# A change to a kernel

A Trainium2 kernel in Tile for eight cores. Each change is traced through the code before it is run; then its result is given, and at the end why.

## The inputs

From the reference program:

~~~python
D_MODEL = 1024
BATCH = 1
SEQ = 256
DEPTH = 1
DEC_BATCH = 1
DEC_SEQ = 1024
PAST_LEN = 256
GRID_W = 64
NA_HEADS = 8
NA_HEAD_DIM = D_MODEL // 16
NA_WIDTH = NA_HEADS * NA_HEAD_DIM
NA_KH = 8
NA_KW = 16
POOL_WINDOWS = (2, 4, 8, 16)
POOL_GROUPS = 4
POOL_WIDTH = D_MODEL // 4
POOL_GROUP_DIM = POOL_WIDTH // POOL_GROUPS
CONV_WIDTH = D_MODEL // 4
CONV_K = 31
N_BRANCH = 3
N_IN = 3 * NA_WIDTH + POOL_WIDTH + 2 * CONV_WIDTH + N_BRANCH * D_MODEL
FFN_HIDDEN = ((8 * D_MODEL + 3 * 256 - 1) // (3 * 256)) * 256
N_MOD = 6
EPS = 1e-6
NEG_INF = -1e30
kernel_name = "hybrid_na_pool_conv_prefix_dit_step"
_drawn_inputs = setup_float32
def setup_float32(seed: int = 0) -> dict:
    key = jax.random.key(0)
    ks = jax.random.split(key, 32)
    def nrm(k, shape, scale):
        return scale * jax.random.normal(k, shape, jnp.float32)
    D = D_MODEL
    kv_shape = (DEC_BATCH, DEPTH, PAST_LEN, NA_HEADS, NA_HEAD_DIM)
    return {
        "x_prompt": nrm(ks[0], (BATCH, SEQ, D), 1.0),
        "x_sample": nrm(ks[1], (DEC_BATCH, DEC_SEQ, D), 1.0),
        "cache_k": nrm(ks[2], kv_shape, 1.0),
        "cache_v": nrm(ks[3], kv_shape, 1.0),
        "c": nrm(ks[4], (DEC_BATCH, D), 1.0),
        "c_ctx": nrm(ks[5], (D,), 1.0),
        "w_mod": nrm(ks[6], (DEPTH, D, N_MOD * D), 0.5 * D ** -0.5),
        "b_mod": nrm(ks[7], (DEPTH, N_MOD * D), 0.02),
        "norm1_g": 1.0 + nrm(ks[8], (DEPTH, D), 0.05),
        "norm2_g": 1.0 + nrm(ks[9], (DEPTH, D), 0.05),
        "w_in": nrm(ks[10], (DEPTH, D, N_IN), D ** -0.5),
        "b_gate": nrm(ks[11], (DEPTH, N_BRANCH * D), 0.02),
        "rpb": nrm(ks[12], (DEPTH, NA_HEADS, 2 * NA_KH - 1, 2 * NA_KW - 1), 0.1),
        "w_oa": nrm(ks[13], (DEPTH, NA_WIDTH, D), NA_WIDTH ** -0.5),
        "w_pool": nrm(ks[14], (DEPTH, POOL_GROUPS, POOL_GROUP_DIM, POOL_GROUP_DIM), POOL_GROUP_DIM ** -0.5),
        "pool_scale": 1.0 + nrm(ks[15], (DEPTH, POOL_WIDTH), 0.05),
        "w_ob": nrm(ks[16], (DEPTH, POOL_WIDTH, D), POOL_WIDTH ** -0.5),
        "w_dw": nrm(ks[17], (DEPTH, CONV_K, CONV_WIDTH), CONV_K ** -0.5),
        "b_dw": nrm(ks[18], (DEPTH, CONV_WIDTH), 0.02),
        "conv_norm_g": 1.0 + nrm(ks[19], (DEPTH, CONV_WIDTH), 0.05),
        "conv_norm_b": nrm(ks[20], (DEPTH, CONV_WIDTH), 0.02),
        "w_oc": nrm(ks[21], (DEPTH, CONV_WIDTH, D), CONV_WIDTH ** -0.5),
        "w_out": nrm(ks[22], (DEPTH, D, D), D ** -0.5),
        "w_gu": nrm(ks[23], (DEPTH, D, 2 * FFN_HIDDEN), D ** -0.5),
        "w_down": nrm(ks[24], (DEPTH, FFN_HIDDEN, D), FFN_HIDDEN ** -0.5),
        "final_g": 1.0 + nrm(ks[25], (D,), 0.05),
    }
def setup_float32(seed=0):
    import zlib
    import numpy as np
    out = dict(_drawn_inputs(seed))
    spreads = {}
    factors = {'cache_k': 6.071,
     'cache_v': 5.044,
     'norm2_g': 3.706,
     'b_gate': 8.0,
     'rpb': 64.0,
     'pool_scale': 7.856,
     'b_dw': 8.0,
     'conv_norm_g': 8.0,
     'conv_norm_b': 33.991}
    for name, (base, spread) in spreads.items():
        noise = np.random.default_rng([zlib.crc32(name.encode()), seed]).standard_normal(out[name].shape)
        drawn = base * np.exp(spread * noise) if base else spread * noise
        out[name] = __import__('jax').numpy.asarray(drawn.astype(out[name].dtype))
    for name, factor in factors.items():
        out[name] = (out[name] * factor).astype(out[name].dtype)
    return out
def setup_inputs():
    return {k: jnp.asarray(v).astype(jnp.bfloat16) for k, v in setup_float32(0).items()}
~~~

## The kernel

This version passes the check below. Parts that the changes do not touch are left out, as marked.

~~~python
import numpy as np
from concourse import bass, mybir
from concourse.masks import make_identity
from concourse.replica_groups import (
    PhysicalAddress,
    get_dma_mask_from_physical,
    logical_to_physical_core_id,
)
from concourse.kernels.custom_comms.mesh import tile_mesh_allgather_device
BF = mybir.dt.bfloat16
F32 = mybir.dt.float32
ALU = mybir.AluOpType
AF = mybir.ActivationFunctionType
AX = mybir.AxisListType
GROUPS = [list(range(8))]
NEG = -1e30
NW = 21
def input_shard_spec():
    eight = ("core_a", "core_b", "hbm")
    return {
        "cache_k": (None, None, None, eight, None),
        "cache_v": (None, None, None, eight, None),
        "rpb": (None, eight, None, None),
    }
# ... lines 25 to 31 left out
    hm = np.ones((8, 128, 2), np.float32)
# ... lines 33 to 43 left out
def kernel(tc, ins, outs):
    nc = tc.nc
    V, S, G, T = nc.vector, nc.scalar, nc.gpsimd, nc.tensor
# ... lines 47 to 51 left out
    rpad_d = nc.dram_tensor("rpad_d", [15, 128], BF)
# ... lines 53 to 56 left out
    PE = mybir.EngineType.PE
    sync_dep = mybir.DependencyInfo(mybir.DependencyClass.Sync, mybir.DependencyReason.DATA)
    with tc.tile_pool(name="c", bufs=1) as cp, \
         tc.tile_pool(name="w", bufs=NW) as wpool, \
         tc.tile_pool(name="t", bufs=2) as tp, \
         tc.tile_pool(name="ps", bufs=1, space=bass.MemoryType.PSUM) as pp, \
         tc.manual_schedule(engines={PE, mybir.EngineType.Activation, mybir.EngineType.DVE, mybir.EngineType.SP}):
        def mm():
            return pp.tile([128, 512], F32, name="mm", tag="mm", bufs=3)
        def mmb():
            return pp.tile([128, 1024], BF, name="mmb", tag="mm", bufs=3)
        def mm2():
            return pp.tile([128, 1024], F32, name="sp", tag="sp", bufs=2)
        issued = []
        def wload(src, shape, after=None):
            t = wpool.tile(shape, BF, name="wt", tag="w")
            d = nc.sync.dma_start(out=t[:], in_=src)
            if len(issued) >= 3:
                tc.add_manual_dep(d.ins, issued[-3].ins.name, sync_dep, reason="queue depth")
            if after is not None:
                tc.add_manual_dep(d.ins, after.ins.name, sync_dep, reason="exchange first")
            issued.append(d)
            return t
        def win_tile(c0, after=None):
            return wload(w_in[:, c0:c0 + 256].rearrange("(k p) n -> p k n", p=128), [128, 8, 256], after)
        def all_to_all(out, src, name):
            with tc.collective(replica_groups=GROUPS, shared_outs=[out], sems=1, stream=name) as cc:
                inc = cc.remote_dma_broadcast_einops(out, src, remote_sem=cc.sems[0], rearrange="R P S F -> S P R F")
                cc.wait_inc(cc.sems[0], inc, acquire=[out])
                return cc.last_trigger
        cT = cp.tile([128, 2, 8], BF, name="cT")
        S.dma_start(out=cT[:, 0, :], in_=ins["c"][0].rearrange("(p j) -> p j", j=8))
        S.dma_start(out=cT[:, 1, :], in_=ins["c_ctx"][:].rearrange("(p j) -> p j", j=8))
        early = cp.tile([128, 8192], BF, name="early", tag="gat2")
        xl, junk, xn = (early[:, 1024 * i:1024 * i + 1024] for i in range(3))
        xnh, xh = (early[0:64, 1024 * i:1024 * i + 1024] for i in (3, 4))
        xnc = early[0:32, 5120:6144]
        hT = early[:, 6144:7936].rearrange("p (k n) -> p k n", k=8)
        wm1 = wload(wmod[:, bass.ds(pid * 256, 256)].rearrange("(p j) n -> p j n", j=8), [128, 8, 256])
        nc.sync.dma_start(out=xl, in_=xs_d[bass.ds(pid * 128, 128), :])
        xc32 = cp.tile([32, 1024], BF, name="xc32")
        nc.sync.dma_start(out=xc32[:], in_=xp_d[bass.ds(pid * 32, 32), :])
        wq = [win_tile(0)]
        for i, (src, off) in enumerate(((xp_d, (pid * 32 + 240) % 256), (xs_d, (pid * 128 + 1008) % 1024),
                                        (xp_d, (pid * 32 + 32) % 256), (xs_d, (pid * 128 + 128) % 1024))):
            nc.sync.dma_start(out=xh[16 * i:16 * i + 16, :], in_=src[bass.ds(off, 16), :])
        idb = cp.tile([128, 128], BF, name="idb")
        make_identity(nc, idb[:])
        mhalf = cp.tile([128, 1], F32, name="mhalf")
        V.memset(mhalf[:], -0.5)
        epsc = cp.tile([128, 1], F32, name="epsc")
        V.memset(epsc[:], 1e-6)
        warm = cp.tile([1, 1], F32, name="warm")
        S.activation(warm[:], epsc[0:1, :], AF.Tanh)
        o256 = cp.tile([128, 128], BF, name="o256")
        V.memset(o256[:], 1.0 / 256)
        o1024 = cp.tile([128, 128], BF, name="o1024")
        V.memset(o1024[:], 1.0 / 1024)
        onef = cp.tile([128, 128], F32, name="onef")
        V.memset(onef[:], 1.0)
        wbd = cp.tile([128, 2, 128], BF, name="wbd")
        V.memset(wbd[:], 0.0)
        rp = cp.tile([15, 128], BF, name="rp")
        V.memset(rp[:], 0.0)
        bb = cp.tile([128, 16, 64], BF, name="bb", tag="bb")
        V.memset(bb[:], 0.0)
        cth = cp.tile([128, 2, 8], F32, name="cth")
        S.activation(cth[:], cT[:], AF.Tanh, scale=0.5)
        vra = cp.tile([56, 128], BF, name="vra")
        S.dma_start(out=vra[0:8, :], in_=ins["norm1_g"][0].rearrange("(a p) -> a p", p=128))
        S.dma_start(out=vra[8:56, :], in_=ins["b_mod"][0].rearrange("(a p) -> a p", p=128))
        sT = cp.tile([128, 2, 8], BF, name="sT")
        V.scalar_tensor_tensor(sT[:], cth[:], 1.0, cT[:], op0=ALU.add, op1=ALU.mult)
        def heat(n):
            w_ = pp.tile([128, 8, 128], BF, name="heat", tag="pt")
            for i in range(n):
                T.transpose(w_[:, i % 8, :], idb[:], idb[:])
        recv = cp.tile([128, 8, 480], BF, name="recv", tag="recv")
        V.memset(recv[64:128, :, :], 0.0)
        heat(32)
        def norm1a(src, n, nm):
            ss = cp.tile([n, 1], F32, name="ss" + nm)
            S.activation(junk[0:n, :], src, AF.Square, accum_out=ss[:])
            return ss
        def norm1(src, dst, n, nm, ss=None):
            ss = norm1a(src, n, nm) if ss is None else ss
            V.tensor_scalar(ss[:], ss[:], 1.0 / 1024, 1e-6, op0=ALU.mult, op1=ALU.add)
            r = cp.tile([n, 1], F32, name="rs" + nm)
            pw_ = G.tensor_tensor(r[:], ss[:], mhalf[0:n, :], op=ALU.pow)
            V.tensor_scalar_mul(dst, src, r[:, 0:1])
            return pw_
        def modcols(wts, nb, name):
            ps = mm()
            for b in range(nb):
                for j in range(8):
                    T.matmul(ps[:, 2 * b:2 * b + 2], wts[b // 2][:, j, 128 * (b % 2):128 * (b % 2) + 128], sT[:, :, j],
                             start=(j == 0), stop=(j == 7))
            m = cp.tile([128, 2 * nb], F32, name=name)
            ev = V.tensor_scalar_mul(m[:], ps[:, 0:2 * nb], 0.5)
            al = cp.tile([128, 8, 2 * nb], F32, name=name + "a")
            tile_mesh_allgather_device(tc, al[:], m[:], "R p f -> S p R f", replica_groups=GROUPS, stream=name)
            return al[:].rearrange("p r (b q) -> p (r b) q", q=2), ev
        def two(v):
            return v.unsqueeze(2).to_broadcast((128, v.shape[1], 2))
        a1, ev1 = modcols([wm1], 2, "m1")
        norm1(xl, xn, 128, "l")
        pwc = norm1(xc32[:], xnc, 32, "c")
        ssh = norm1a(xh, 64, "h")
        vr = cp.tile([110, 128], BF, name="vr")
# ... lines 166 to 171 left out
        vdmas.append(G.dma_start(out=vr[40:102, :], in_=ins["w_dw"][0].rearrange("k (c p) -> (k c) p", p=128)))
        vdmas.append(G.dma_start(out=vr[102:110, :], in_=ins["final_g"][:].rearrange("(a p) -> a p", p=128)))
        for d in vdmas:
            tc.add_manual_dep(d.ins, pwc.ins.name, sync_dep, reason="later")
# ... lines 176 to 178 left out
        vta = cp.tile([128, 56], F32, name="vta")
        V.tensor_copy(vta[:], pva[:, 0:56])
        bmt = vta[:, 8:56]
        B1 = cp.tile([128, 8], F32, name="B1")
        V.scalar_tensor_tensor(B1[:], bmt[:, 8:16], 1.0, vta[:, 0:8], op0=ALU.add, op1=ALU.mult)
        wq.append(win_tile(256 * 1, ev1))
        hm = cp.tile([128, 2], F32, name="hm")
# ... lines 186 to 188 left out
        kcr = cp.tile([128, 2, 64], BF, name="kcr")
        nc.sync.dma_start(out=kcr[:], in_=ins["cache_k"][0, 0, :, 0, :].rearrange("(a p) d -> p a d", p=128))
        wq.append(win_tile(256 * 3))
        nc.sync.dma_start(out=rpad_d[:, :], in_=rp[:])
        neg = cp.tile([128, 192], F32, name="neg")
        nc.sync.dma_start(out=neg[:], in_=neg_d[:, :])
        wq.append(win_tile(256 * 4))
        vc = cp.tile([128, 2, 64], BF, name="vc")
        nc.sync.dma_start(out=vc[:], in_=ins["cache_v"][0, 0, :, 0, :].rearrange("(a p) d -> p a d", p=128))
        wq.append(win_tile(256 * 5))
        wc = {1: win_tile(1536 + 256)}
        skew = bass.AP(tensor=rpad_d[:, :].tensor, offset=0, ap=[[1, 64], [128, 15], [1, 64]])
        nc.sync.dma_start(out=bb[0:64, 0:15, :], in_=skew)
        nc.sync.dma_start(out=bb[64:128, 1:16, :], in_=skew)
        wc[2] = win_tile(1536 + 512)
        phs = []
        for k0 in (0, 4):
            ph = mmb()
            phs.append(ph)
            for k in range(k0, k0 + 4):
                T.transpose(ph[:, (k - k0) * 128:(k - k0) * 128 + 128], xn[:, 128 * k:128 * k + 128], idb[:])
        phc = mmb()
        for k in range(8):
            T.transpose(phc[:, 32 * k:32 * k + 32], xnc[:, 128 * k:128 * k + 128], idb[0:32, 0:32])
        heat(22)
        s1 = cp.tile([128, 8, 2], F32, name="s1")
        A1 = cp.tile([128, 8, 2], F32, name="A1")
        V.tensor_tensor(A1[:], a1[:, 8:16, :], two(vta[:, 0:8]), op=ALU.mult)
        V.tensor_tensor(A1[:], A1[:], two(B1[:]), op=ALU.add)
        V.tensor_tensor(s1[:], a1[:, 0:8, :], two(bmt[:, 0:8]), op=ALU.add)
        for k in range(4):
            a, b = (k, k + 4)
            o = 128 * k
            V.tensor_scalar(hT[:, a, 32:160], phs[0][:, o:o + 128], A1[:, a, 0:1], s1[:, a, 0:1], op0=ALU.mult, op1=ALU.add)
            S.activation(hT[:, b, 32:160], phs[1][:, o:o + 128], AF.Identity, scale=A1[:, b, 0:1], bias=s1[:, b, 0:1])
        hc = cp.tile([128, 8, 32], F32, name="hc", tag="th")
        V.tensor_tensor(hc[:], phc[:, 0:256].rearrange("p (k n) -> p k n", k=8), A1[:, :, 1:2].to_broadcast((128, 8, 32)), op=ALU.mult)
        V.tensor_tensor(hT[:, :, 160:192], hc[:], s1[:, :, 1:2].to_broadcast((128, 8, 32)), op=ALU.add)
        send = cp.tile([64, 8, 480], BF, name="send", tag="send")
        def qkv(t):
            ps = mm()
            pv2 = ps[:, 0:320].rearrange("p (b n) -> p b n", b=2)
            for b in range(2):
                for k in (0, 4, 1, 5, 2, 6, 3, 7):
                    T.matmul(pv2[:, b, :], wq[t][:, k, 128 * b:128 * b + 128], hT[:, k, 32:192], start=(k == 0), stop=(k == 7))
            h0 = 4 * (t % 2)
            o = 160 * (t // 2)
            for h in range(2):
                dst = send[:, h0 + h:h0 + h + 3:2, o:o + 160]
                s_ = pv2[64 * h:64 * h + 64, :, :]
                if t % 2:
                    ev = V.tensor_scalar_mul(dst, s_, 0.125) if t < 2 else V.tensor_copy(dst, s_)
                else:
                    ev = S.mul(dst, s_, 0.125) if t < 2 else S.copy(dst, s_)
            return ev
        norm1(xh, xnh, 64, "h", ssh)
        qkv(0)
        qkv(1)
        qkv(2)
        ph = mmb()
        phv = ph[:, 0:512].rearrange("p (k n) -> p k n", k=8)
        for k in range(8):
            T.transpose(phv[:, k, :], xnh[:, 128 * k:128 * k + 128], idb[0:64, 0:64])
        for i, c in enumerate((0, 16, 192, 208)):
            q = 1 - i % 2
            dst = hT[:, :, c:c + 16]
            V.tensor_tensor(dst, phv[:, :, 16 * i:16 * i + 16], A1[:, :, q:q + 1].to_broadcast((128, 8, 16)), op=ALU.mult)
            V.tensor_tensor(dst, dst, s1[:, :, q:q + 1].to_broadcast((128, 8, 16)), op=ALU.add)
        qkv(3)
        pv = mmb()
        T.transpose(pv[:, 0:110], vr[:, :], idb[0:110, 0:110])
        vt = cp.tile([128, 110], F32, name="vt")
        V.tensor_copy(vt[:], pv[:, 0:110])
        V.tensor_scalar_mul(vt[:, 8:32], vt[:, 8:32], 0.5)
        V.tensor_scalar_mul(vt[:, 34:38], vt[:, 34:38], 0.5)
        V.tensor_scalar_mul(vt[:, 40:102], vt[:, 40:102], 0.5)
        arena = cp.tile([128, 8192], BF, name="arena", tag="gat1")
        dg = arena[:, 0:3968].rearrange("p (k n) -> p k n", k=31)
        gt = arena[:, 4096:7936].rearrange("p (k n) -> p k n", k=24)
        for k0 in range(0, 31, 8):
            n = min(8, 31 - k0)
            G.tensor_tensor(dg[:, k0:k0 + n, :], idb[:].unsqueeze(1).to_broadcast((128, n, 128)),
                            vt[:, 41 + 2 * k0:40 + 2 * (k0 + n):2].unsqueeze(2).to_broadcast((128, n, 128)), op=ALU.mult)
        V.tensor_scalar_mul(hT[:, :, 0:32], hT[:, :, 0:32], hm[:, 0:1])
        V.tensor_scalar_mul(hT[:, :, 192:224], hT[:, :, 192:224], hm[:, 1:2])
        kcT = cp.tile([128, 256], BF, name="kcT")
        V.memset(kcT[64:128, :], 0.0)
        pk = mmb()
        for a in range(2):
            T.transpose(pk[0:64, 128 * a:128 * a + 128], kcr[:, a, :], idb[:])
        V.tensor_copy(kcT[0:64, :], pk[0:64, 0:256])
        qkv(4)
        sent = qkv(5)
        all_to_all(recv[0:64, :, :], send[:], "qkv")
        wc[0] = win_tile(1536, sent)
        gorder = [4, 5, 6, 7, 8, 9, 10, 11, 0, 1, 2, 3]
        wg = {t: win_tile(2304 + 256 * t) for t in gorder[:2]}
        for g in range(4):
            h = g % 2
            nc.sync.dma_start(out=wbd[64 * h:64 * h + 64, g // 2, 64 * h:64 * h + 64], in_=ins["w_pool"][0, g])
        rc = cp.tile([128, 2, 160], F32, name="rc")
        nc.sync.dma_start(out=rc[:], in_=rc_d[bass.ds(pid, 1), :, :, :].rearrange("o p c t -> (o p) c t"))
        wg.update({t: win_tile(2304 + 256 * t) for t in gorder[2:8]})
        wob = wload(ins["w_ob"][0].rearrange("(k p) n -> p k n", p=128), [128, 2, 1024])
        woc = wload(ins["w_oc"][0].rearrange("(k p) n -> p k n", p=128), [128, 2, 1024])
        for t in gorder[8:]:
            wg[t] = win_tile(2304 + 256 * t)
        wm2 = wload(wmod[:, bass.ds(pid * 512 + 2048, 256)].rearrange("(p j) n -> p j n", j=8), [128, 8, 256])
        wm3 = wload(wmod[:, bass.ds(pid * 512 + 2304, 256)].rearrange("(p j) n -> p j n", j=8), [128, 8, 256])
        woa = [wload(ins["w_oa"][0][256 * i:256 * i + 256, :].rearrange("(k p) n -> p k n", p=128), [128, 2, 1024]) for i in range(2)]
        wo = [wload(ins["w_out"][0][:, 256 * t:256 * t + 256].rearrange("(k p) n -> p k n", p=128), [128, 8, 256]) for t in range(4)]
        flip = cp.tile([128, 128], BF, name="flip")
        V.tensor_copy(flip[:], neg[:, 64:192])
        V.tensor_tensor(bb[:], bb[:], neg[:, 0:64].unsqueeze(1).to_broadcast((128, 16, 64)), op=ALU.add)
        bbi = cp.tile([128, 10, 64], BF, name="bbi")
        V.tensor_copy(bbi[:, 0:9, :], bb[:, 3:12, :])
# ... lines 305 to 307 left out
        def proj224(w):
            ps = mm()
            o = ps[:, 0:448].rearrange("p (b n) -> p b n", b=2)
            for b in range(2):
                for k in range(8):
                    T.matmul(o[:, b, :], w[:, k, 128 * b:128 * b + 128], hT[:, k, :], start=(k == 0), stop=(k == 7))
            return o
        segs = ((16, 0, 144), (208, 144, 16), (0, 160, 16), (160, 176, 48))
        ca = proj224(wc[1])
        cg = proj224(wc[2])
        th = cp.tile([128, 2, 224], F32, name="th", tag="th")
        S.activation(th[:], cg, AF.Tanh, scale=0.5)
        hw = cp.tile([128, 2, 224], BF, name="hw")
        for (a, o, n) in segs:
            V.scalar_tensor_tensor(hw[:, :, o:o + n], th[:, :, a:a + n], 1.0, ca[:, :, a:a + n], op0=ALU.add, op1=ALU.mult)
        kvo = cp.tile([32, 1024], BF, name="kvo", tag="kvo")
        def new_kv():
            pkv = mmb()
            for kind in range(2):
                for h in range(8):
                    o = 512 * kind + 64 * h
                    c = 160 * (kind + 1) + 128
                    T.transpose(pkv[0:32, o:o + 64], send[:, h, c:c + 32], idb[0:64, 0:64])
            S.copy(kvo[:], pkv[0:32, :])
        xT = cp.tile([128, 8, 160], BF, name="xT", tag="xT")
        def residual():
            for k0 in (0, 4):
                ph = mmb()
                for k in range(k0, k0 + 4):
                    o = (k - k0) * 160
                    cs = slice(128 * k, 128 * k + 128)
                    T.transpose(ph[:, o:o + 128], xl[:, cs], idb[:])
                    T.transpose(ph[:, o + 128:o + 160], xc32[:, cs], idb[0:32, 0:32])
                S.copy(xT[:, k0:k0 + 4, :].rearrange("p k n -> p (k n)"), ph[:, 0:640])
        def gate(t):
            ps = mm()
            for b in range(2):
                for k in range(8):
                    T.matmul(ps[:, 160 * b:160 * b + 160], wg[t][:, k, 128 * b:128 * b + 128], hT[:, k, 32:192], start=(k == 0), stop=(k == 7))
            for b in range(2):
                i = 2 * t + b
                S.activation(gt[:, i, :], ps[:, 160 * b:160 * b + 160], AF.Tanh, scale=0.5, bias=vt[:, 8 + i:9 + i])
        def pool_mix():
            s2 = cp.tile([128, 2, 224], F32, name="s2")
            G.tensor_tensor(s2[:, :, 0:223], pw[:, :, 0:223], pw[:, :, 1:224], op=ALU.add)
            s4 = cp.tile([128, 2, 224], F32, name="s4")
            G.tensor_tensor(s4[:, :, 0:221], s2[:, :, 0:221], s2[:, :, 2:223], op=ALU.add)
            s8 = cp.tile([128, 224], F32, name="s8")
            G.tensor_tensor(s8[:, 0:217], s4[:, 1, 0:217], s4[:, 1, 4:221], op=ALU.add)
            s16 = cp.tile([128, 224], F32, name="s16")
            G.tensor_tensor(s16[:, 0:209], s8[:, 0:209], s8[:, 8:217], op=ALU.add)
            po_ = cp.tile([128, 2, 160], F32, name="po_")
            for (o, n, c) in ((16, 128, 0), (176, 32, 128)):
                for g, w in enumerate((2, 4, 8, 16)):
                    ph = slice(64 * (g % 2), 64 * (g % 2) + 64)
                    i = o - w // 2
                    s_ = (s2[ph, 0, i:i + n], s4[ph, 0, i:i + n], s8[ph, i:i + n], s16[ph, i:i + n])[g]
                    G.tensor_tensor(po_[ph, g // 2, c:c + n], s_, rc[ph, g // 2, c:c + n], op=ALU.mult)
            pl = cp.tile([128, 2, 160], BF, name="pl")
            for (o, n, c) in ((16, 128, 0), (176, 32, 128)):
                G.tensor_tensor(pl[:, :, c:c + n], po_[:, :, c:c + n], pw[:, :, o:o + n], op=ALU.subtract)
            return pl
        acc = cp.tile([128, 2, 192], F32, name="acc")
        acc2 = cp.tile([128, 192], F32, name="acc2")
        def conv0(ks):
            for k in ks:
                a = acc2[:] if k % 2 else acc[:, 0, :]
                w = vt[:, 40 + 2 * k:41 + 2 * k]
                if k == 0:
                    V.tensor_scalar(a, hw[:, 0, 1:193], w, vt[:, 32:33], op0=ALU.mult, op1=ALU.add)
                elif k == 1:
                    V.tensor_scalar(a, hw[:, 0, 2:194], w, None, op0=ALU.mult)
                else:
                    V.scalar_tensor_tensor(a, hw[:, 0, k + 1:k + 193], w, a, op0=ALU.mult, op1=ALU.add)
                if k == 30:
                    V.tensor_tensor(acc[:, 0, :], acc[:, 0, :], acc2[:], op=ALU.add)
        def conv1():
            ps = mm()
            for k in range(31):
                T.matmul(ps[:, 0:192], dg[:, k, :], hw[:, 1, k + 1:k + 193], start=(k == 0), stop=(k == 30))
            S.activation(acc[:, 1, :], ps[:, 0:192], AF.Identity, bias=vt[:, 33:34])
        vtok = cp.tile([128, 10, 64], BF, name="vtok")
        vcx = cp.tile([128, 3, 256], BF, name="vcx")
# ... lines 391 to 398 left out
        osend = cp.tile([128, 8, 64], BF, name="osend")
        csend = cp.tile([32, 8, 64], BF, name="csend")
        def scores(r):
            sp = mm2()
            if r < 8:
                edge = r in (0, 1, 6, 7)
                j0 = (0, 0, 0, 1, 2, 3, 4, 4)[r]
                nl = 512 if edge else 640
                q = recv[:, r, 0:128]
                bias = bb[:, 2 * j0 - 2 * r + 7:2 * j0 - 2 * r + 15, :] if edge else bbi[:, 0:8, :]
                T.matmul(sp[:, nl:nl + 256], q, kcT[:], start=True, stop=True)
                T.matmul(sp[:, 0:512], q, recv[:, j0:j0 + 4, 160:288], start=True, stop=False)
                if not edge:
                    T.matmul(sp[:, 512:640], q, recv[:, j0 + 4, 160:288], start=True, stop=False)
                    T.matmul(sp[:, 512:640], flip[:], bbi[:, 8:10, :].rearrange("p a b -> p (a b)"), start=False, stop=True)
                T.matmul(sp[:, 0:512], flip[:], bias.rearrange("p a b -> p (a b)"), start=False, stop=True)
                n = nl + 256
                kb = [(128 * i, vtok[:, j0 + i, :]) for i in range(nl // 128)]
                kb += [(nl + 128 * i, vc[:, i, :]) for i in range(2)]
            else:
                a = r - 8
                n = 256
                T.matmul(sp[:, 0:256], vcx[:, 0, 128 * a:128 * a + 128], vcx[:, 1, :], start=True, stop=True)
                kb = [(128 * i, vtok[:, 8 + i, :]) for i in range(2)]
            mx = tp.tile([128, 1], F32, name="mx")
            V.tensor_reduce(mx[:], sp[:, 0:n], axis=AX.X, op=ALU.max, negate=True)
            p = tp.tile([128, 896], BF, name="p")
            sm = tp.tile([128, 1], F32, name="sm", bufs=3)
            S.activation(p[:, 0:n], sp[:, 0:n], AF.Exp, bias=mx[:], accum_out=sm[:])
            return r, p, sm, kb
        def turn(st):
            r, p, sm, kb = st
            pt = pp.tile([128, 8, 128], BF, name="pt", tag="pt")
            for i, (c, _) in enumerate(kb):
                T.transpose(pt[:, i, :], p[:, c:c + 128], idb[:])
            pts = tp.tile([128, 7, 128], BF, name="pts")
            nk = len(kb)
            S.copy(pts[:, 0:nk, :], pt[:, 0:nk, :])
            return r, pts, sm, kb
        def weigh(st):
            r, pts, sm, kb = st
            po = mm()
            for i, (c, v) in enumerate(kb):
                T.matmul(po[:, 0:64], pts[:, i, :], v, start=(i == 0), stop=(i == len(kb) - 1))
            ri = tp.tile([128, 1], F32, name="ri", bufs=3)
            V.reciprocal(ri[:], sm[:])
            if r < 8:
                return V.tensor_scalar_mul(osend[:, r, :], po[:, 0:64], ri[:])
            else:
                for i in range(4):
                    ps_ = slice(32 * i, 32 * i + 32)
                    V.tensor_scalar_mul(csend[:, 4 * (r - 8) + i, :], po[ps_, 0:64], ri[ps_, :])
        zb = cp.tile([128, 2, 160], BF, name="zb")
        def pool_out():
            ps = mm()
            for b in range(2):
                T.matmul(ps[:, 160 * b:160 * b + 160], wbd[:, b, :], pl[:, b, :], start=True, stop=True)
            for b in range(2):
                S.mul(zb[:, b, :], ps[:, 160 * b:160 * b + 160], vt[:, 38 + b:39 + b])
        hb = cp.tile([128, 2, 160], BF, name="hb")
        xc = cp.tile([128, 2, 160], F32, name="xc")
        xq = cp.tile([128, 2, 160], BF, name="xq")
        def conv_cast():
            S.copy(hb[:, :, 0:128], acc[:, :, 0:128])
            S.copy(hb[:, :, 128:160], acc[:, :, 160:192])
        def conv_mean():
            pmean = mm()
            for b in range(2):
                T.matmul(pmean[:, 0:160], o256[:], hb[:, b, :], start=(b == 0), stop=(b == 1))
            for (a, c, n) in ((0, 0, 128), (160, 128, 32)):
                V.tensor_tensor(xc[:, :, c:c + n], acc[:, :, a:a + n], pmean[:, c:c + n].unsqueeze(1).to_broadcast((128, 2, n)), op=ALU.subtract)
            S.activation(xq[:], xc[:], AF.Square)
        dl = cp.tile([128, 128], F32, name="dl")
        dc = cp.tile([32, 32], F32, name="dc")
        def conv_var():
            pvar = mm()
            for (q, c, n) in ((0, 0, 128), (1, 128, 32)):
                for b in range(2):
                    T.matmul(pvar[0:n, q:q + 1], xq[:, b, c:c + n], o256[:, 0:1], start=(b == 0), stop=(b == 1))
            for (q, n, d) in ((0, 128, dl), (1, 32, dc)):
                v = cp.tile([n, 1], F32, name=f"cv{q}")
                V.tensor_scalar(v[:], pvar[0:n, q:q + 1], 1e-6, None, op0=ALU.add)
                r = cp.tile([n, 1], F32, name=f"cr{q}")
                G.tensor_tensor(r[:], v[:], mhalf[0:n, :], op=ALU.pow)
                V.tensor_scalar_mul(d[:], idb[0:n, 0:n], r[:])
        sc = cp.tile([128, 2, 160], BF, name="sc")
        def conv_out():
            prv = mm()
            T.matmul(prv[:, 0:128], onef[:], dl[:], start=True, stop=True)
            T.matmul(prv[:, 128:160], onef[0:32, :], dc[:], start=True, stop=True)
            yn = cp.tile([128, 2, 160], F32, name="yn")
            tn = cp.tile([128, 2, 160], F32, name="tn")
            V.tensor_tensor(xc[:], xc[:], prv[:, 0:160].unsqueeze(1).to_broadcast((128, 2, 160)), op=ALU.mult)
            for b in range(2):
                V.tensor_scalar(yn[:, b, :], xc[:, b, :], vt[:, 34 + b:35 + b], vt[:, 36 + b:37 + b], op0=ALU.mult, op1=ALU.add)
            S.activation(tn[:], yn[:], AF.Tanh)
            V.scalar_tensor_tensor(sc[:], tn[:], 1.0, yn[:], op0=ALU.add, op1=ALU.mult)
        tbc = cp.tile([128, 8, 160], BF, name="tbc", tag="tbc")
        def pair(ps):
            return ps[:, 0:320].rearrange("p (m n) -> p m n", m=2)
        def side(b, m0):
            w, y = ((wob, zb), (woc, sc))[b]
            ps = mm()
            for m in (m0, m0 + 1):
                for k in range(2):
                    T.matmul(pair(ps)[:, m - m0, :], w[:, k, 128 * m:128 * m + 128], y[:, k, :], start=(k == 0), stop=(k == 1))
            g_ = gt[:, 8 + 8 * b + m0:10 + 8 * b + m0, :]
            if b == 0:
                V.scalar_tensor_tensor(tbc[:, m0:m0 + 2, :], g_, 1.0, pair(ps), op0=ALU.add, op1=ALU.mult)
            else:
                t3 = tp.tile([128, 2, 160], BF, name="t3", bufs=2)
                V.scalar_tensor_tensor(t3[:], g_, 1.0, pair(ps), op0=ALU.add, op1=ALU.mult)
                V.tensor_tensor(tbc[:, m0:m0 + 2, :], tbc[:, m0:m0 + 2, :], t3[:], op=ALU.add)
        hg1 = cp.tile([128, 8, 2], F32, name="hg1")
        s2_ = cp.tile([128, 8, 2], F32, name="s2_")
        A2 = cp.tile([128, 8, 2], F32, name="A2")
        g2 = cp.tile([128, 8, 2], F32, name="g2")
        def mod2(a2):
            V.tensor_tensor(hg1[:], a2[:, 0:8, :], two(bmt[:, 16:24]), op=ALU.add)
            V.tensor_tensor(s2_[:], a2[:, 8:16, :], two(bmt[:, 24:32]), op=ALU.add)
            V.tensor_tensor(A2[:], a2[:, 16:24, :], two(bmt[:, 32:40]), op=ALU.add)
            V.tensor_tensor(g2[:], a2[:, 24:32, :], two(bmt[:, 40:48]), op=ALU.add)
            V.tensor_scalar_mul(hg1[:], hg1[:], 0.5)
            V.scalar_tensor_tensor(A2[:], A2[:], 1.0, two(vt[:, 0:8]), op0=ALU.add, op1=ALU.mult)
        yrec = cp.tile([128, 8, 64], BF, name="yrec")
        crec = cp.tile([32, 8, 64], BF, name="crec")
        order = [8, 9, 0, 1, 2, 3, 4, 5, 6, 7]
        st = scores(order[0])
        prev = None
        for i, r in enumerate(order):
            nxt = scores(order[i + 1]) if i < 9 else None
            conv0(range(4 * i, min(31, 4 * i + 4)))
            if i == 0:
                pw = cp.tile([128, 2, 224], F32, name="pw")
                pin = proj224(wc[0])
                for (a, o, n) in segs:
                    S.copy(pw[:, :, o:o + n], pin[:, :, a:a + n])
                pl = pool_mix()
            if i == 2:
                conv1()
            if i == 5:
                pool_out()
            if i == 8:
                a2, _ = modcols([wm2, wm3], 4, "m2")
            if i < 8:
                gate(gorder[i])
            if prev is not None:
                weigh(prev)
            if i == 2:
                all_to_all(crec[:], csend[:], "oc")
            prev = turn(st)
            st = nxt
            if i == 8:
                conv_cast()
                gate(gorder[8])
        side(0, 0)
        side(0, 2)
        conv_mean()
        sent = weigh(prev)
        all_to_all(yrec[:], osend[:], "o")
        gate(gorder[9])
        conv_var()
        gate(gorder[10])
        side(0, 4)
        side(0, 6)
        conv_out()
        gate(gorder[11])
        residual()
        mod2(a2)
        for m0 in range(0, 8, 2):
            side(1, m0)
        chunks = ((0, 0, 64), (0, 64, 64), (1, 128, 32))
        dl2 = cp.tile([1, 1], F32, name="dl2")
        S.activation(dl2[:], gt[0:1, 7, 0:1], AF.Square)
        S.activation(dl2[:], dl2[:], AF.Sqrt)
        yT = cp.tile([128, 4, 160], BF, name="yT")
        def turn_ctx():
            py = mmb()
            for k in range(4):
                T.transpose(py[:, 32 * k:32 * k + 32], crec[:, 2 * k:2 * k + 2, :].rearrange("p h d -> p (h d)"), idb[0:32, 0:32])
            S.copy(yT[:, :, 128:160], py[:, 0:128].rearrange("p (k n) -> p k n", k=4))
        def turn_lat():
            for k0 in (0, 2):
                py = mmb()
                for k in (k0, k0 + 1):
                    T.transpose(py[:, 128 * (k - k0):128 * (k - k0) + 128], yrec[:, 2 * k:2 * k + 2, :].rearrange("p h d -> p (h d)"), idb[:])
                src = py[:, 0:256].rearrange("p (k n) -> p k n", k=2)
                if k0:
                    S.copy(yT[:, k0:k0 + 2, 0:128], src)
                else:
                    V.tensor_copy(yT[:, k0:k0 + 2, 0:128], src)
        mg = cp.tile([128, 8, 160], BF, name="mg", tag="mg")
        def merge(ci):
            q, c, n = chunks[ci]
            ps = mm()
            pv_ = ps[:, 0:8 * n].rearrange("p (m n) -> p m n", m=8)
            for m in range(8):
                for k in range(4):
                    T.matmul(pv_[:, m, :], woa[k // 2][:, k % 2, 128 * m:128 * m + 128], yT[:, k, c:c + n], start=(k == 0), stop=(k == 3))
            ta = tp.tile([128, 8, 64], BF, name="ta", bufs=2)
            V.scalar_tensor_tensor(ta[:, :, 0:n], gt[:, 0:8, c:c + n], 1.0, pv_, op0=ALU.add, op1=ALU.mult)
            V.tensor_tensor(mg[:, :, c:c + n], ta[:, :, 0:n], tbc[:, :, c:c + n], op=ALU.add)
        xm = cp.tile([128, 8, 160], F32, name="xm")
        sx = cp.tile([128, 2048], BF, name="sx", tag="send")
        xsq = sx[:, 0:1280].rearrange("p (m n) -> p m n", m=8)
        zrow = sx[0:1, 1280:1792]
        V.memset(zrow, 0.0)
        h2 = cp.tile([128, 8, 160], BF, name="h2")
        def wout(ci, h):
            q, c, n = chunks[ci]
            ps = mm()
            for m in range(4 * h, 4 * h + 4):
                for k in range(8):
                    T.matmul(ps[:, n * (m % 4):n * (m % 4) + n], wo[m // 2][:, k, 128 * (m % 2):128 * (m % 2) + 128], mg[:, k, c:c + n], start=(k == 0), stop=(k == 7))
            for m in range(4 * h, 4 * h + 4):
                V.scalar_tensor_tensor(xm[:, m, c:c + n], ps[:, n * (m % 4):n * (m % 4) + n], hg1[:, m, q:q + 1], xT[:, m, c:c + n], op0=ALU.mult, op1=ALU.add)
            S.activation(xsq[:, 4 * h:4 * h + 4, c:c + n], xm[:, 4 * h:4 * h + 4, c:c + n], AF.Square)
        def rstd(ci, nm):
            q, c, n = chunks[ci]
            pss = mm() if nm == "n2" else pp.tile([128, 512], F32, name="pss", tag="pt")
            for m in range(8):
                T.matmul(pss[0:n, 0:1], xsq[:, m, c:c + n], o1024[:, 0:1], start=(m == 0), stop=(m == 7))
            v = cp.tile([n, 1], F32, name=f"{nm}v{ci}")
            S.activation(v[:], pss[0:n, 0:1], AF.Sqrt, bias=epsc[0:n, :])
            r = cp.tile([n, 1], F32, name=f"{nm}r{ci}")
            V.reciprocal(r[:], v[:])
            return r
        def sumsq(ci):
            q, c, n = chunks[ci]
            r = rstd(ci, "n2")
            d = cp.tile([n, n], F32, name=f"n2d{ci}")
            V.tensor_scalar_mul(d[:], idb[0:n, 0:n], r[:])
            return d
        def norm2(ci, d):
            q, c, n = chunks[ci]
            pr = mm()
            T.matmul(pr[:, 0:n], onef[0:n, :], d[:], start=True, stop=True)
            for h in range(2):
                ms = slice(4 * h, 4 * h + 4)
                xr = tp.tile([128, 4, 64], F32, name="xr", bufs=2)
                V.tensor_tensor(xr[:, :, 0:n], xm[:, ms, c:c + n], pr[:, 0:n].unsqueeze(1).to_broadcast((128, 4, n)), op=ALU.mult)
                for m in range(4 * h, 4 * h + 4):
                    if m % 2:
                        V.tensor_scalar(h2[:, m, c:c + n], xr[:, m % 4, 0:n], A2[:, m, q:q + 1], s2_[:, m, q:q + 1], op0=ALU.mult, op1=ALU.add)
                    else:
                        S.activation(h2[:, m, c:c + n], xr[:, m % 4, 0:n], AF.Identity, scale=A2[:, m, q:q + 1], bias=s2_[:, m, q:q + 1])
        turn_ctx()
        new_kv()
        merge(2)
        turn_lat()
        wout(2, 0)
        merge(0)
        wout(2, 1)
        merge(1)
        d2 = sumsq(2)
        wout(0, 0)
        wout(0, 1)
        norm2(2, d2)
        wout(1, 0)
        d0 = sumsq(0)
        wout(1, 1)
        gu = cp.tile([128, 22, 160], BF, name="gu", tag="recv")
        wgu = ins["w_gu"][0]
        def ffn_mm(pab, ws, c, n):
            for (w, o) in ws:
                for b in range(2):
                    for k in range(8):
                        T.matmul(pab[:, o + 160 * b + c:o + 160 * b + c + n], w[:, k, 128 * b:128 * b + 128], h2[:, k, c:c + n], start=(k == 0), stop=(k == 7))
        def glu(t, pab):
            sl = tp.tile([128, 320], F32, name="sl")
            S.activation(sl[:], pab[:, 0:320], AF.Silu)
            V.tensor_tensor(gu[:, 2 * t:2 * t + 2, :].rearrange("p b n -> p (b n)"), sl[:], pab[:, 512:832], op=ALU.mult)
        ND = 3
        wd = []
        accs = []
        def open_acc():
            for _ in chunks:
                ps = mm()
                T.matmul(ps[:], zrow[:, 0:128], zrow, start=True, stop=False)
                accs.append(ps)
        def down(t, ci):
            q, c, n = chunks[ci]
            pv_ = accs[ci][:, 0:8 * n].rearrange("p (m n) -> p m n", m=8)
            for m in range(8):
                for k in range(2):
                    T.matmul(pv_[:, m, :], wd[t][:, k, 128 * m:128 * m + 128], gu[:, 2 * t + k, c:c + n],
                             start=False, stop=(t == 10 and m == 7 and k == 1))
        for t in range(11):
            wa = wload(wgu[:, 256 * t:256 * t + 256].rearrange("(k p) n -> p k n", p=128), [128, 8, 256], sent if t == 0 else None)
            wb = wload(wgu[:, 2816 + 256 * t:2816 + 256 * t + 256].rearrange("(k p) n -> p k n", p=128), [128, 8, 256])
            wd.append(wload(ins["w_down"][0][256 * t:256 * t + 256, :].rearrange("(k p) n -> p k n", p=128), [128, 2, 1024]))
# ... lines 690 to 718 left out
        xo = cp.tile([128, 8, 160], BF, name="xo", tag="mg")
        xg = cp.tile([128, 8, 160], BF, name="xg", tag="xT")
        def finish(ci):
            q, c, n = chunks[ci]
            for t in range(ND, 11):
                down(t, ci)
            pv_ = accs[ci][:, 0:8 * n].rearrange("p (m n) -> p m n", m=8)
            for h in range(2):
                ms = slice(4 * h, 4 * h + 4)
                for m in range(4):
                    V.scalar_tensor_tensor(xo[:, 4 * h + m, c:c + n], pv_[:, 4 * h + m, :], g2[:, 4 * h + m, q:q + 1], xm[:, 4 * h + m, c:c + n], op0=ALU.mult, op1=ALU.add)
                S.activation(xsq[:, ms, c:c + n], xo[:, ms, c:c + n], AF.Square)
                V.tensor_tensor(xg[:, ms, c:c + n], xo[:, ms, c:c + n], vt[:, 102 + 4 * h:106 + 4 * h].unsqueeze(2).to_broadcast((128, 4, n)), op=ALU.mult)
        def last(ci):
            q, c, n = chunks[ci]
            ss = rstd(ci, "n3")
            yo = cp.tile([n, 1024], BF, name=f"yo{ci}", tag=("yo", "bb", "tbc")[ci])
            for h in range(2):
                pt = pp.tile([128, 2048], BF, name="ptl", tag="sp", bufs=2)
# ... lines 738 to 751 left out
        ga = cp.tile([128, 8192], BF, name="ga", tag="gat2")
        gb = cp.tile([128, 4096], BF, name="gb", tag="gat1")
# ... lines 754 to 760 left out
        with tc.collective(replica_groups=GROUPS, shared_outs=[ga[:], gb[:]], sems=4, stream="out") as cc:
            for arm in tc.SwitchCoreId([mybir.EngineType.Pool, mybir.EngineType.SP]):
# ... lines 763 to 773 left out
                if rank == 0:
                    for i, (src, dst, n) in enumerate(parts):
                        cc.wait_inc(cc.sems[i], total, acquire=[dst])
                        if i == 0:
                            for kind in range(2):
# ... lines 779 to 786 left out
~~~

## The check

Each version is built for the chip and then run in the instruction-level simulator with its race detector on. The run must end, and the outputs must be finite and agree with the reference within bounds. A version can fail by a data race, a semaphore race, a deadlock, NaN or inf, wrong values, a read of memory that it has not written, or a refusal by the build. The simulator fills memory that was never written with NaN and refuses most reads of bytes that still belong to an earlier tile. Tile gives a tile its slot at its first write; tiles of one tag take their slots in the order in which the code first writes them, while other ready work may be reordered; a deadlock over slots is found when the kernel is built.

## Change 1, to the kernel above

~~~diff
--- before.py
+++ after.py
@@ -112,8 +112,6 @@
         V.memset(o256[:], 1.0 / 256)
         o1024 = cp.tile([128, 128], BF, name="o1024")
         V.memset(o1024[:], 1.0 / 1024)
-        onef = cp.tile([128, 128], F32, name="onef")
-        V.memset(onef[:], 1.0)
         wbd = cp.tile([128, 2, 128], BF, name="wbd")
         V.memset(wbd[:], 0.0)
         rp = cp.tile([15, 128], BF, name="rp")
@@ -236,15 +234,11 @@
             for h in range(2):
                 dst = send[:, h0 + h:h0 + h + 3:2, o:o + 160]
                 s_ = pv2[64 * h:64 * h + 64, :, :]
-                if t % 2:
-                    ev = V.tensor_scalar_mul(dst, s_, 0.125) if t < 2 else V.tensor_copy(dst, s_)
-                else:
-                    ev = S.mul(dst, s_, 0.125) if t < 2 else S.copy(dst, s_)
+                ev = S.mul(dst, s_, 0.125) if t < 2 else S.copy(dst, s_)
             return ev
         norm1(xh, xnh, 64, "h", ssh)
         qkv(0)
         qkv(1)
-        qkv(2)
         ph = mmb()
         phv = ph[:, 0:512].rearrange("p (k n) -> p k n", k=8)
         for k in range(8):
@@ -254,6 +248,9 @@
             dst = hT[:, :, c:c + 16]
             V.tensor_tensor(dst, phv[:, :, 16 * i:16 * i + 16], A1[:, :, q:q + 1].to_broadcast((128, 8, 16)), op=ALU.mult)
             V.tensor_tensor(dst, dst, s1[:, :, q:q + 1].to_broadcast((128, 8, 16)), op=ALU.add)
+        V.tensor_scalar_mul(hT[:, :, 0:32], hT[:, :, 0:32], hm[:, 0:1])
+        V.tensor_scalar_mul(hT[:, :, 192:224], hT[:, :, 192:224], hm[:, 1:2])
+        qkv(2)
         qkv(3)
         pv = mmb()
         T.transpose(pv[:, 0:110], vr[:, :], idb[0:110, 0:110])
@@ -269,8 +266,6 @@
             n = min(8, 31 - k0)
             G.tensor_tensor(dg[:, k0:k0 + n, :], idb[:].unsqueeze(1).to_broadcast((128, n, 128)),
                             vt[:, 41 + 2 * k0:40 + 2 * (k0 + n):2].unsqueeze(2).to_broadcast((128, n, 128)), op=ALU.mult)
-        V.tensor_scalar_mul(hT[:, :, 0:32], hT[:, :, 0:32], hm[:, 0:1])
-        V.tensor_scalar_mul(hT[:, :, 192:224], hT[:, :, 192:224], hm[:, 1:2])
         kcT = cp.tile([128, 256], BF, name="kcT")
         V.memset(kcT[64:128, :], 0.0)
         pk = mmb()
@@ -280,9 +275,10 @@
         qkv(4)
         sent = qkv(5)
         all_to_all(recv[0:64, :, :], send[:], "qkv")
-        wc[0] = win_tile(1536, sent)
         gorder = [4, 5, 6, 7, 8, 9, 10, 11, 0, 1, 2, 3]
-        wg = {t: win_tile(2304 + 256 * t) for t in gorder[:2]}
+        wg = {gorder[0]: win_tile(2304 + 256 * gorder[0], sent)}
+        wc[0] = win_tile(1536)
+        wg[gorder[1]] = win_tile(2304 + 256 * gorder[1])
         for g in range(4):
             h = g % 2
             nc.sync.dma_start(out=wbd[64 * h:64 * h + 64, g // 2, 64 * h:64 * h + 64], in_=ins["w_pool"][0, g])
@@ -468,27 +464,18 @@
             for (a, c, n) in ((0, 0, 128), (160, 128, 32)):
                 V.tensor_tensor(xc[:, :, c:c + n], acc[:, :, a:a + n], pmean[:, c:c + n].unsqueeze(1).to_broadcast((128, 2, n)), op=ALU.subtract)
             S.activation(xq[:], xc[:], AF.Square)
-        dl = cp.tile([128, 128], F32, name="dl")
-        dc = cp.tile([32, 32], F32, name="dc")
+        cr = cp.tile([128, 160], F32, name="cr")
         def conv_var():
             pvar = mm()
-            for (q, c, n) in ((0, 0, 128), (1, 128, 32)):
-                for b in range(2):
-                    T.matmul(pvar[0:n, q:q + 1], xq[:, b, c:c + n], o256[:, 0:1], start=(b == 0), stop=(b == 1))
-            for (q, n, d) in ((0, 128, dl), (1, 32, dc)):
-                v = cp.tile([n, 1], F32, name=f"cv{q}")
-                V.tensor_scalar(v[:], pvar[0:n, q:q + 1], 1e-6, None, op0=ALU.add)
-                r = cp.tile([n, 1], F32, name=f"cr{q}")
-                G.tensor_tensor(r[:], v[:], mhalf[0:n, :], op=ALU.pow)
-                V.tensor_scalar_mul(d[:], idb[0:n, 0:n], r[:])
+            for b in range(2):
+                T.matmul(pvar[:, 0:160], o256[:], xq[:, b, :], start=(b == 0), stop=(b == 1))
+            V.tensor_scalar(cr[:], pvar[:, 0:160], 1e-6, None, op0=ALU.add)
+            G.tensor_tensor(cr[:], cr[:], mhalf[:].to_broadcast((128, 160)), op=ALU.pow)
         sc = cp.tile([128, 2, 160], BF, name="sc")
         def conv_out():
-            prv = mm()
-            T.matmul(prv[:, 0:128], onef[:], dl[:], start=True, stop=True)
-            T.matmul(prv[:, 128:160], onef[0:32, :], dc[:], start=True, stop=True)
             yn = cp.tile([128, 2, 160], F32, name="yn")
             tn = cp.tile([128, 2, 160], F32, name="tn")
-            V.tensor_tensor(xc[:], xc[:], prv[:, 0:160].unsqueeze(1).to_broadcast((128, 2, 160)), op=ALU.mult)
+            V.tensor_tensor(xc[:], xc[:], cr[:].unsqueeze(1).to_broadcast((128, 2, 160)), op=ALU.mult)
             for b in range(2):
                 V.tensor_scalar(yn[:, b, :], xc[:, b, :], vt[:, 34 + b:35 + b], vt[:, 36 + b:37 + b], op0=ALU.mult, op1=ALU.add)
             S.activation(tn[:], yn[:], AF.Tanh)
@@ -527,46 +514,49 @@
         prev = None
         for i, r in enumerate(order):
             nxt = scores(order[i + 1]) if i < 9 else None
-            conv0(range(4 * i, min(31, 4 * i + 4)))
+            conv0(range(5 * i, min(31, 5 * i + 5)))
             if i == 0:
+                conv1()
+            if i == 8:
+                conv_mean()
+                a2, _ = modcols([wm2, wm3], 4, "m2")
+            if i == 6:
+                pool_out()
+            if 1 <= i <= 8:
+                gate(gorder[i - 1])
+            if i == 1:
                 pw = cp.tile([128, 2, 224], F32, name="pw")
                 pin = proj224(wc[0])
                 for (a, o, n) in segs:
                     S.copy(pw[:, :, o:o + n], pin[:, :, a:a + n])
                 pl = pool_mix()
-            if i == 2:
-                conv1()
-            if i == 5:
-                pool_out()
-            if i == 8:
-                a2, _ = modcols([wm2, wm3], 4, "m2")
-            if i < 8:
-                gate(gorder[i])
+            if i == 9:
+                side(0, 0)
+                conv_var()
             if prev is not None:
                 weigh(prev)
             if i == 2:
                 all_to_all(crec[:], csend[:], "oc")
             prev = turn(st)
             st = nxt
+            if i == 7:
+                conv_cast()
             if i == 8:
-                conv_cast()
                 gate(gorder[8])
-        side(0, 0)
         side(0, 2)
-        conv_mean()
+        side(0, 4)
         sent = weigh(prev)
         all_to_all(yrec[:], osend[:], "o")
+        conv_out()
+        side(0, 6)
         gate(gorder[9])
-        conv_var()
+        for m0 in range(0, 8, 2):
+            side(1, m0)
         gate(gorder[10])
-        side(0, 4)
-        side(0, 6)
-        conv_out()
+        mod2(a2)
         gate(gorder[11])
         residual()
-        mod2(a2)
-        for m0 in range(0, 8, 2):
-            side(1, m0)
+        new_kv()
         chunks = ((0, 0, 64), (0, 64, 64), (1, 128, 32))
         dl2 = cp.tile([1, 1], F32, name="dl2")
         S.activation(dl2[:], gt[0:1, 7, 0:1], AF.Square)
@@ -625,25 +615,25 @@
             return r
         def sumsq(ci):
             q, c, n = chunks[ci]
-            r = rstd(ci, "n2")
-            d = cp.tile([n, n], F32, name=f"n2d{ci}")
-            V.tensor_scalar_mul(d[:], idb[0:n, 0:n], r[:])
-            return d
+            pss = mm()
+            for m in range(8):
+                T.matmul(pss[:, 0:n], o1024[:], xsq[:, m, c:c + n], start=(m == 0), stop=(m == 7))
+            r = cp.tile([128, n], F32, name=f"n2r{ci}")
+            S.activation(r[:], pss[:, 0:n], AF.Sqrt, bias=epsc[:])
+            V.reciprocal(r[:], r[:])
+            return r
         def norm2(ci, d):
             q, c, n = chunks[ci]
-            pr = mm()
-            T.matmul(pr[:, 0:n], onef[0:n, :], d[:], start=True, stop=True)
             for h in range(2):
                 ms = slice(4 * h, 4 * h + 4)
                 xr = tp.tile([128, 4, 64], F32, name="xr", bufs=2)
-                V.tensor_tensor(xr[:, :, 0:n], xm[:, ms, c:c + n], pr[:, 0:n].unsqueeze(1).to_broadcast((128, 4, n)), op=ALU.mult)
+                V.tensor_tensor(xr[:, :, 0:n], xm[:, ms, c:c + n], d[:].unsqueeze(1).to_broadcast((128, 4, n)), op=ALU.mult)
                 for m in range(4 * h, 4 * h + 4):
                     if m % 2:
                         V.tensor_scalar(h2[:, m, c:c + n], xr[:, m % 4, 0:n], A2[:, m, q:q + 1], s2_[:, m, q:q + 1], op0=ALU.mult, op1=ALU.add)
                     else:
                         S.activation(h2[:, m, c:c + n], xr[:, m % 4, 0:n], AF.Identity, scale=A2[:, m, q:q + 1], bias=s2_[:, m, q:q + 1])
         turn_ctx()
-        new_kv()
         merge(2)
         turn_lat()
         wout(2, 0)
~~~

### Trace

1. Hunks in order.
 - `onef` and its memset go.
 - `qkv` evacuates every `t` on `S`.
 - `qkv(2)` moves behind the halo transposes. The two `hm` masks on `hT` move before it.
 - The order of `wc[0]` and `wg[4]` in tag "w" swaps; the `sent` dependency moves to `wg[4]`.
 - `conv_var`/`conv_out`: `dl`, `dc`, `cv*`, `cr*` and the `prv` bank go; `cr` [128,160] comes.
 - Main loop: `conv0` takes five taps a trip; `conv1`, `pool_out`, `gate`, the `pw` block, `conv_mean`, `side(0,0)`, `conv_var` and `conv_cast` change trips. The tail is reordered and `new_kv` moves up.
 - `sumsq`/`norm2`: the row reciprocal is computed broadcast on 128 partitions as `n2r{ci}`; `pr` goes.

2. Does a reader of `onef` remain? Its printed readers were the two `prv` matmuls and the `pr` matmul, all removed. Lines 690 to 718 and 738 to 751 are left out; nothing printed suggests another use.

3. `qkv` evacuation. For t=1 and h=1 the source is `pv2[64:128]` and the target `send[0:64, 5:8:2, 0:160]`: [64,2,160] on both sides. ScalarE reads PSUM, allowed by the Trainium skill's PSUM page, and writes bf16 to SBUF. Heads for t=1 are 4,6 and 5,7, as before. `sent` is now the last `S.copy` of `qkv(5)`, still an instruction with `.ins`. Closed.

4. Do the moved masks meet a `hT` column not yet written? The loop before them writes c = 0, 16, 192, 208, each 16 wide: exactly 0:32 and 192:224. `qkv(2..5)` read only `hT[:, k, 32:192]`, disjoint from the masks. `hm` is created before the `kcr` load; its filling is in left-out lines 186 to 188, ahead of both the old and the new place. The first reader of masked columns, `proj224(wc[1])`, comes later. On PE the order is `qkv(0)`, `qkv(1)`, `ph` transposes, `qkv(2)`; the third "mm" slot goes to `ph`, and `qkv(2)` takes `qkv(0)`'s slot, freed by ScalarE work that needs nothing later. No cycle.

5. Weight slots, NW = 21. Before the swap point: `wm1`, six `wq` (one evidently among the left-out lines), `wc[1]`, `wc[2]`, nine in all. Then `wg[4]` 10, `wc[0]` 11, `wg[5]` 12, `wg[6..11]` 18, `wob` 19, `woc` 20, `wg[0..3]` 24, `wm2`/`wm3` 26, `woa` 28, `wo` 32. Tile 32 needs eleven released. Those are the nine, plus `wg[4]` and `wc[0]`, both read at i=1: `gate(gorder[0])` and then `proj224(wc[0])`. Could PE at i=1 wait on an SP load queued behind that wait? Tiles 10 and 11 are loaded far ahead of tile 32, and no trip up to 1 reads a tile past 11. Later, FFN loads take the slots of `wg[5]` onward, freed as `gate` runs; they are written after the loop. `wg.update` takes `gorder[2:8]`, so index 1 is not lost. No deadlock.

6. `conv0(range(5*i, min(31, 5*i+5)))`: i=0 gives 0..4, i=3 gives 15..19, i=5 gives 25..29, i=6 gives 30, i=7 gives range(35,31), empty. Taps 0 and 1 initialise `acc[:,0]` and `acc2`; k=30 adds them at i=6. `conv1` at i=0 writes `acc[:,1]` from `dg` and `hw`, both written before the loop. `conv_cast` runs at the end of i=7, so both halves are complete. `conv_mean` at i=8 reads `hb`, written at i=7. `conv_var` at i=9 reads `xq`, written by `conv_mean`. The chain holds.

7. Pool branch. `pw` is written and `pool_mix` called at i=1; `pool_out` at i=6 reads `pl`. `zb` is ready for `side(0,0)` at i=9. The copies through `segs` cover 0:224 (0..144, 144..160, 160..176, 176..224). Good.

8. Gates. i=1..8 run `gorder[0..7]` = 4..11, filling `gt` 8..23. At i=8 `gorder[8]` = 0 fills `gt` 0,1. The tail runs 1, 2, 3, filling 2..7. `side(0,m0)` needs 8..15, filled by i=4; `side(1,m0)` needs 16..23, filled by i=8. `dl2` reads `gt[0:1,7,0:1]`, written by `gate(gorder[11])` just before. Are all `side(0,*)` ahead of `side(1,*)`, which adds to `tbc`? Yes: 0 at i=9, then 2, 4, 6, then the side-1 loop. That loop follows `conv_out`, which writes `sc`. Closed.

9. New variance. `o256` is [128,128] of 1/256, so `o256.T @ xq` summed over b puts the channel mean of squares in every partition of `pvar[:,0:160]`, within one bank, one group, 160 columns. The column layout of `xq` matches `xc`: 0:128 and 128:160. `cr` is written whole by VectorE from PSUM, then raised to -0.5 on GpSimd. Is that operand legal? Both inputs are SBUF fp32; `mhalf[:].to_broadcast((128,160))` is a step-0 read of a written [128,1]. The in-place output has the identical pattern. `conv_out` multiplies `xc` by `cr` broadcast over the middle axis. Both start at partition 0, so the VectorE page's quadrant hang does not apply. Same number as the old diagonal trick.

10. Does GpSimd order cross the exchanges badly? `pow` at i=9 now follows the "m2" exchange and precedes "o". The m2 send on each core depends on `modcols` at i=8, which needs `wm2`, `wm3` and `sT`, and on steps written before it, so no core's send waits for another's later step. "oc" at i=2 follows `weigh` of r=8 (i=1) and r=9 (i=2), with `csend` complete. No cross-core cycle. The loop's `a2` is read by `mod2` in the tail, before `wout`.

11. PSUM "mm" has three slots. Open at once before the loop, among others: `ca` and `cg`, read before trip 0. Every later function (`conv_mean`, `conv_var`, `side`, `gate`, `modcols`, `pool_out`, `sumsq`) takes one tile and evacuates it in the same call; `conv_out` and `norm2` now take none. No evacuation needs a later mm tile.

12. `new_kv` and tag "send". Formerly `V.memset(zrow, 0.0)`, the first write of `sx`, stood before the last reads of `send`; now `new_kv` precedes it. The memset waits for `new_kv`'s PE transposes. These wait for mm slots released by `S.copy` in `residual` and the gates, none of them behind that memset. `send` keeps its columns 288:320 and 448:480. Safe.

13. `sumsq`: `o1024.T @ xsq` gives the mean over 1024 channels in all 128 partitions, n ≤ 64 columns. Sqrt with `epsc[:]`, then an in-place reciprocal with matching patterns. `sumsq(2)` follows `wout(2,1)` and `sumsq(0)` follows `wout(0,1)`, so `xsq` is written. `d[:].unsqueeze(1)` broadcasts [128,n] to (128,4,n), matching `xr` and `xm`. Names `n2r0..2` are distinct. The calls for chunk 1 lie in left-out lines and pass the same returned object.

14. Space: `onef`, `dl` and `dc` leave, `cr` adds 640 bytes a partition, and `n2r` replaces `n2d` of equal width. It shrinks.

15. Weighing: no fault followed through. The riskiest new access is the broadcast `cr` path, closed by `T.matmul(pvar[:, 0:160], o256[:], xq[:, b, :], ...)` writing all that `cr` reads. Next is the reordered `new_kv`, which only loosens the slot order. The forecast is a pass, with residual doubt in the left-out lines.

Verdict before the run: it passes the check (chance of passing: 90 in 100).

### Result

The version passed the check.

## Why change 1 passed

A near version deadlocked:

~~~text
concourse.bass_interp.DeadlockException: Deadlock detected!
Tile gb_3115 (needed by I-3117, InstRemoteDMABroadcastHostgenTriggerAnt from kernel.py::751) is waiting for a slot of tag 'gat1' of pool 'c' (bufs=1); all of that tag's slots are held by arena_453.
Tile sx_1427 (needed by I-1428, InstMemset from kernel.py::594) is waiting for a slot of tag 'send' of pool 'c' (bufs=1); all of that tag's slots are held by send_346.
[cut]
~~~

From that version to this one:

~~~diff
--- before.py
+++ after.py
@@ -557,4 +557,5 @@
         gate(gorder[11])
         residual()
+        new_kv()
         chunks = ((0, 0, 64), (0, 64, 64), (1, 128, 32))
         dl2 = cp.tile([1, 1], F32, name="dl2")
@@ -647,5 +648,4 @@
         d0 = sumsq(0)
         wout(1, 1)
-        new_kv()
         gu = cp.tile([128, 22, 160], BF, name="gu", tag="recv")
         wgu = ins["w_gu"][0]
~~~

The easiest place to break is the one-slot tag "send". `sx` takes it at its first write, `V.memset(zrow, 0.0)`, so that memset must wait for the last read of `send`, the transposes in `new_kv`. The rule comes from the check's text: a tile gets its slot at its first write, in code order.

Here `new_kv()` stands right after `residual()`, before the memset. Its transposes need an "mm" slot, freed by ScalarE reads that wait for nothing behind the memset, so `send` is released.

The near version has `new_kv()` after `wout(1, 1)`. Its message names the pair: `sx_1427`, needed by the InstMemset I-1428, waits for the slot held by `send_346`. The rest of the cycle is likely, read from the code under `manual_schedule`: the memset holds back VectorE, `merge` writes `mg` there, the `wout` matmuls read `mg`, and TensorE reaches `new_kv` only after them. The wait of `gb_3115` on `arena_453` is likely a consequence, since `merge` reads `gt` in that arena.

The kernel before the change also had `new_kv()` after the memset. It was protected by standing directly after `turn_ctx()`, ahead of `merge(2)`, where TensorE and ScalarE need no VectorE work queued behind the memset.

On a chip. No chip run of this version is shown, and a pass in the simulator leaves that open.

The trace in hindsight. Step 12 decided it: it found the tag "send" dependence and that the mm slots `new_kv` needs are freed by ScalarE, not by work behind the memset. The near run confirms that this order matters. Step 15 put `cr` first as the riskiest access and this second, though the near run broke at the second.

The list of later functions in step 11 is incomplete: `residual` and `turn_lat` take two "mm" tiles each, and the three tiles of `open_acc` stay open past its call, until `finish` reads them.

The pass settles for the simulator the doubts about `cr` in `pow` and the swapped weight slots. Step 5 assumed a sixth `wq` load in left-out lines. Steps 2, 4 and 13 leaned on left-out lines for `onef`, `hm` and the chunk 1 calls.

To carry over. When a block that reads a one-slot tile is moved relative to the next tile's first write on that tag, check that every engine reaching those reads can do so without work queued behind that write.
